# A change to a kernel

A Trainium2 kernel in Tile. Each change is traced through the code before it is run; then its result is given, and at the end why.

## The inputs

From the reference program:

~~~python
D_MODEL = 1024
BATCH = 1
SEQ = 512
DEPTH = 2
DEC_BATCH = 8
DEC_SEQ = 8
PAST_LEN = 4096
PAGE_SIZE = 128
N_EVEN = (DEPTH + 1) // 2
N_ODD = DEPTH // 2
H_A = 4
DK_A = 128
DV_A = 128
W_A = H_A * DV_A
H_B = 4
W_B = D_MODEL // 2
BLK_B = W_B // H_B
LRU_C = 8.0
CONV_W = 4
D_INNER_C = 2 * D_MODEL
P_C = 64
H_C = D_INNER_C // P_C
N_C = 128
G_C = 4
HPG_C = H_C // G_C
CONV_DIM_C = D_INNER_C + 2 * G_C * N_C
IN_C = D_INNER_C + CONV_DIM_C + H_C
IN_EVEN = 2 * H_A * DK_A + 2 * W_A + 2 * W_B
D_FF = -(-8 * D_MODEL // (3 * 256)) * 256
PLE_DIM = 256
CHUNK = 64
EPS = 1e-6
F32 = jnp.float32
kernel_name = 'hgrn2_rglru_mamba2_hybrid_step'
~~~

The reference program's inputs, by name, type and shape:

~~~text
x_prompt: float32 [1, 512, 1024]
x_sample: float32 [8, 8, 1024]
state_hgrn: float32 [1, 8, 4, 128, 128]
state_lru_h: float32 [1, 8, 512]
state_lru_conv: float32 [1, 8, 3, 512]
state_ssm: float32 [1, 8, 32, 64, 128]
state_ssm_conv: float32 [1, 8, 3, 3072]
p_prompt: float32 [2, 1, 512, 256]
p_sample: float32 [2, 8, 8, 256]
g_mix: float32 [2, 1024]
g_ffn: float32 [2, 1024]
g_ple: float32 [2, 1024]
g_final: float32 [1024]
w_even_in: float32 [1, 1024, 3072]
hgrn_lb: float32 [1, 512]
hgrn_gnorm: float32 [1, 512]
lru_conv_w: float32 [1, 4, 512]
lru_conv_b: float32 [1, 512]
lru_wa: float32 [1, 4, 128, 128]
lru_ba: float32 [1, 4, 128]
lru_wx: float32 [1, 4, 128, 128]
lru_bx: float32 [1, 4, 128]
lru_lam: float32 [1, 512]
w_even_out: float32 [1, 1024, 1024]
ssm_in: float32 [1, 1024, 5152]
ssm_conv_w: float32 [1, 4, 3072]
ssm_conv_b: float32 [1, 3072]
ssm_dt_bias: float32 [1, 32]
ssm_a_log: float32 [1, 32]
ssm_d: float32 [1, 32]
ssm_gnorm: float32 [1, 2048]
ssm_out: float32 [1, 2048, 1024]
ffn_w1: float32 [2, 1024, 2816]
ffn_w3: float32 [2, 1024, 2816]
ffn_w2: float32 [2, 2816, 1024]
ple_up: float32 [2, 256, 1024]
ple_gate: float32 [2, 1024, 1024]
~~~

## The kernel

This version passes the check below. Parts that the changes do not touch are left out, as marked.

~~~python
import math
from contextlib import ExitStack
import numpy as np
import concourse.bacc as _bacc
import concourse.bass as bass
import concourse.tile as tile
from concourse import mybir
from concourse._compat import with_exitstack
from concourse.bass_utils import run_bass_kernel_spmd
F = mybir.dt.float32
R = mybir.dt.float32r
I32 = mybir.dt.int32
U8 = mybir.dt.uint8
AF = mybir.ActivationFunctionType
OP = mybir.AluOpType
P = 128
D = 1024
KD = D // P
SEQ = 512
NB = 8
LB = 8
T = SEQ + NB * LB
HF = T // 2
NCH = SEQ // P
EPS = 1e-6
DFF = 2816
NF = DFF // P
CW = 4
LRU_C = 8.0
NH = 4
TP = (CW - 1) + SEQ + NB * (CW - 1 + LB)
TC = TP - (CW - 1)
SB0 = SEQ + CW - 1
SBW = CW - 1 + LB
NG = 4
RAW, WPRE = 2, 3
UPB, UB, YB, EB, ECB, LOOK = 1, 7, 12, 1, 1, 2
OUT_AT = {4: [(0, range(0, 4))], 5: [(0, range(4, 8))], 8: [(1, range(0, 4))], 9: [(1, range(4, 8))],
          12: [(2, range(0, 3))], 13: [(2, range(3, 5))], 14: [(2, range(5, 7))], 15: [(2, range(7, 8)), (3, range(8))]}
GT = [[4 * g, 4 * g + 1, 4 * g + 2, 4 * g + 3, 16 + g, 20 + g] for g in range(NG)]
LEVELS = (64, 32, 16, 8, 4, 2, 1)
def param_table():
    names = [("g_mix", 2 * KD), ("g_ffn", 2 * KD), ("g_ple", 2 * KD), ("g_final", KD), ("lb", 4), ("gnorm", 4),
             ("lcw", 16), ("lcb", 4), ("lba", 4), ("lbx", 4), ("lam", 4), ("scw", 96), ("scb", 24), ("sgn", 16),
             ("sd", 16), ("dtb", 1), ("alog", 1), ("lh0", 4 * NB)]
    off, at = {}, 0
    for n, w in names:
        off[n] = at
        at += w
    return off, at
PAR, NPAR = param_table()
def const_table():
    names = [("ident", P), ("ones", P), ("smask", T), ("tri", P), ("tri8", 64), ("blk", NB), ("vblk", NB), ("sel", 32), ("psel", 64)]
    off, at = {}, 0
    for n, w in names:
        off[n] = at
        at += w
    return off, at
CST, NCST = const_table()
@with_exitstack
def trunk(ctx, tc, a, stop=None):
    nc = tc.nc
    V, S, G, PE = nc.vector, nc.scalar, nc.gpsimd, nc.tensor
    cp = ctx.enter_context(tc.tile_pool(name="const", bufs=1))
    wp = ctx.enter_context(tc.tile_pool(name="weights", bufs=2))
    ac = ctx.enter_context(tc.tile_pool(name="acts", bufs=16))
    tp = ctx.enter_context(tc.tile_pool(name="tmp", bufs=2))
    pm = ctx.enter_context(tc.tile_pool(name="pmm", bufs=2, space=bass.MemoryType.PSUM))
    pq = ctx.enter_context(tc.tile_pool(name="psc", bufs=2, space=bass.MemoryType.PSUM))
    cst = cp.tile([P, NCST], F, name="cst")
    par = cp.tile([P, NPAR], F, name="par")
    x = [cp.tile([P, T], F, name=f"x{k}") for k in range(KD)]
# ... lines 73 to 77 left out
    def c_(name, w, rows=P):
        return cst[:rows, CST[name]:CST[name] + w]
# ... lines 80 to 82 left out
    def pcol(name, i=0, n=1):
        return par[:, PAR[name] + i:PAR[name] + i + n]
    def v2(t):
        return t.rearrange("p (a b) -> p a b", a=2)
    def seqs(t, w):
        return t[:, SEQ:].rearrange("p (b w) -> p b w", w=w)
    def smp_in(up):
        return up[:, SB0:].rearrange("p (b w) -> p b w", w=SBW)
    def smp_out(u):
        return smp_in(u)[:, :, :LB]
    def pad_evac(up, ps, r, buf):
        smp = smp_in(up)
        G.memset(up[:, :3], 0.0)
        G.tensor_copy(smp[:, :, :3], buf.rearrange("p (b w) -> p b w", w=3))
        V.tensor_tensor(up[:, 3:3 + HF], ps[:, 0, :], r[:, :HF], op=OP.mult)
        V.tensor_tensor(up[:, 3 + HF:3 + SEQ], ps[:, 1, :SEQ - HF], r[:, HF:SEQ], op=OP.mult)
        V.tensor_tensor(smp[:, :, 3:], ps[:, 1, SEQ - HF:].rearrange("p (b w) -> p b w", w=LB), seqs(r, LB), op=OP.mult)
    def conv_state(up, out):
        G.tensor_copy(out[:, :3], up[:, SEQ:SEQ + 3])
        G.tensor_copy(out[:, 3:].rearrange("p (b w) -> p b w", w=3), smp_in(up)[:, :, SBW - 3:])
    def tmp(tag, bufs=2, w=T, dt=F):
        return tp.tile([P, w], dt, tag=tag, name=tag, bufs=bufs)
    def bank(name="s", tag="s"):
        return pq.tile([P, 512], F, tag=tag, name=name)
    def split(src, pool, tag, scale=None, n=T, bufs=None):
        hi = pool.tile([P, n], R, tag=tag + "h", name=tag + "h", bufs=bufs)
        lo = pool.tile([P, n], R, tag=tag + "l", name=tag + "l", bufs=bufs)
        if scale is None:
            S.activation(hi, src, AF.Copy)
            V.tensor_tensor(lo, src, hi.bitcast(F), op=OP.subtract)
        else:
            S.activation(hi, src, AF.Copy, scale=scale)
            V.scalar_tensor_tensor(lo, src, scale, hi.bitcast(F), op0=OP.mult, op1=OP.subtract)
        return hi, lo
    def wraw(ap, kt):
        raw = wp.tile([P, 1024], F, tag="raw", name="wraw", bufs=RAW)[:, :kt * P]
        nc.sync.dma_start(raw, ap)
        return raw
    def wsplit(raw, kt, pool, bufs):
        hi = pool.tile([P, 1024], R, tag="whi", name="whi", bufs=bufs)[:, :kt * P]
        lo = pool.tile([P, 1024], R, tag="wlo", name="wlo", bufs=bufs)[:, :kt * P]
        S.activation(hi, raw, AF.Copy)
        V.tensor_tensor(lo, raw, hi.bitcast(F), op=OP.subtract)
        return hi, lo
    def wload(ap, kt):
        return wsplit(wraw(ap, kt), kt, wp, 2)
    def mm_half(ps, wts, acts, s, last_first=False):
        n = len(acts)
        for j, k in enumerate(reversed(range(n)) if last_first else range(n)):
            m = acts[k]
            wh, wl = wts[k // 8]
            cols = slice((k % 8) * P, (k % 8 + 1) * P)
            h, l = (t[s] if isinstance(t, tuple) else t[:, s * HF:(s + 1) * HF] for t in m)
            for i, (w, v) in enumerate(((wh, h), (wh, l), (wl, h))):
                PE.matmul(ps, w[:, cols], v, start=(j == 0 and i == 0), stop=(j == n - 1 and i == 2))
    def wtiles(ap, n):
        return [wload(ap[:, k * P:min(k + 8, n) * P], min(8, n - k)) for k in range(0, n, 8)]
    def gemm(ap, acts, by_half=True, last_first=False):
        ps = pm.tile([P, 2, 512], F, tag="mm", name="mm")
        n = len(acts)
        if not by_half:
            for k0 in range(0, n, 6):
                kt = min(6, n - k0)
                wh, wl = wload(ap[:, k0 * P:(k0 + kt) * P], kt)
                for j in range(kt):
                    k = k0 + j
                    h, l = acts[k]
                    for i, (w, m) in enumerate(((wh, h), (wh, l), (wl, h))):
                        for s in range(2):
                            PE.matmul(ps[:, s, :HF], w[:, j * P:(j + 1) * P], m[:, half(s)],
                                      start=(k == 0 and i == 0), stop=(k == n - 1 and i == 2))
            return ps[:, :, :HF]
        wts = wtiles(ap, n)
        for s in range(2):
            mm_half(ps[:, s, :HF], wts, acts, s, last_first)
        return ps[:, :, :HF]
    def chunk(c):
        return slice(c * P, (c + 1) * P) if c < NCH else slice(SEQ, T)
    def rnorm(accs, n, lo, hi, outs):
        w = hi - lo
        nch = -(-w // P)
        last = w - (nch - 1) * P
        ps = bank("ssq")
# ... lines 166 to 169 left out
        ms = tp.tile([P, nch], F, tag="ms", name="ms")
        y = tp.tile([P, nch], F, tag="ry", name="ry")
        t = tp.tile([P, nch], F, tag="rt", name="rt")
        V.tensor_scalar(ms, ps[:, :nch], 1.0 / n, EPS, op0=OP.mult, op1=OP.add)
        V.tensor_scalar(t.bitcast(I32), ms.bitcast(I32), 1, None, op0=OP.logical_shift_right)
        V.tensor_scalar(y.bitcast(I32), t.bitcast(I32), -1.0, float(0x5F3759DF), op0=OP.mult, op1=OP.add)
        for _ in range(3):
            V.scalar_tensor_tensor(t, y, -0.5, y, op0=OP.mult, op1=OP.mult)
            V.tensor_tensor(t, t, ms, op=OP.mult)
            V.scalar_tensor_tensor(y, t, 1.5, y, op0=OP.add, op1=OP.mult)
        dg = tmp("t1", 2)
        f = nch - 1
        V.tensor_tensor(dg[:, :f * P].rearrange("p (c m) -> p c m", m=P), ident[:, None, :].to_broadcast([P, f, P]),
                        y[:, :f, None].to_broadcast([P, f, P]), op=OP.mult)
        V.tensor_scalar(dg[:, f * P:w], ident[:, P - last:], y[:, f:], None, op0=OP.mult)
        for b0 in range(0, w, 512):
            b1 = min(w, b0 + 512)
            pb = bank("rbc")
            for c0 in range(b0, b1, P):
                c1 = min(w, c0 + P)
                PE.matmul(pb[:, c0 - b0:c1 - b0], ones, dg[:, c0:c1], start=True, stop=True)
            for out, sc in outs:
                S.activation(out[:, lo + b0:lo + b1], pb[:, :b1 - b0], AF.Copy, scale=sc)
    def half(s):
        return slice(s * HF, (s + 1) * HF)
    class XIn:
        def __init__(self, gname=None, gi=0, norm=True):
            self.gname, self.gi, self.norm = gname, gi, norm
            self.parts = [[[None, None], [None, None]] for _ in range(KD)]
            self.r = None
        def cut(self, s, k):
            scale = None if self.gname is None else pcol(self.gname, self.gi + k)
            hi, lo = split(x[k][:, half(s)], ac, "xa", scale=scale, n=HF)
            self.parts[k][0][s], self.parts[k][1][s] = hi, lo
        def half(self, s):
            if self.norm:
                if self.r is None:
                    self.r = tmp("rb", 2)
                acc = tp.tile([P, HF], F, tag="ach", name="ach", bufs=1)
            for k in range(KD):
                self.cut(s, k)
                if self.norm:
                    square_add(acc, x[k][:, half(s)], k == 0)
                if k % 4 == 3:
                    yield
            if self.norm:
                rnorm([acc], D, s * HF, (s + 1) * HF, [(self.r, 1.0)])
        def whole(self):
            self.r = tmp("rb", 2)
            acc = tmp("acc", 1)
            for k in range(KD):
                square_add(acc, x[k], k == 0)
                self.cut(0, k)
            rnorm([acc], D, 0, T, [(self.r, 1.0)])
            for k in range(KD):
                self.cut(1, k)
            return self
        def both(self):
            for s in range(2):
                run(self.half(s))
            return self
        @property
        def acts(self):
            return [(tuple(h), tuple(l)) for h, l in self.parts]
    def run(gen):
        for _ in gen:
            pass
    def square_add(acc, src, first):
        if first:
            S.activation(acc, src, AF.Square)
        else:
            sq = tmp("t2", 2)[:, :src.shape[-1]]
            S.activation(sq, src, AF.Square)
            V.tensor_tensor(acc, acc, sq, op=OP.add)
    def out_proj(w, acts, r=None, by_half=True, last_first=True, ms=range(KD)):
        for m in ms:
            ps = gemm(w[m], acts, by_half, last_first)
            for s in range(2):
                xh, src = x[m][:, half(s)], ps[:, s]
                if r is not None:
                    t = tmp("t1", 2)[:, :HF]
                    V.tensor_tensor(t, src, r[:, half(s)], op=OP.mult)
                    G.tensor_tensor(xh, xh, t, op=OP.add)
                else:
                    V.tensor_tensor(xh, src, xh, op=OP.add)
    def wcols(w, k0, n):
        return [w[m][:, k0 * P:(k0 + n) * P] for m in range(KD)]
    def transpose_chunks(src, dst):
        ps = bank("tr")
        for c in range(NCH):
            PE.transpose(ps[:, chunk(c)], src[:, chunk(c)], ident)
        S.activation(dst[:, :NCH, :], ps.rearrange("p (c m) -> p c m", c=NCH), AF.Copy)
        ps = bank("trs")
        PE.transpose(ps[:64, :P], src[:, SEQ:T], ident)
        S.activation(dst[:64, NCH, :], ps[:64, :P], AF.Copy)
    def even_mixer():
        xin = XIn("g_mix", 0).both()
        acts, r = xin.acts, xin.r
        w_in, w_out = a["w_ein"], a["w_eout"]
        with ExitStack() as es:
            hp = es.enter_context(tc.tile_pool(name="even", bufs=2))
            msk = hp.tile([P, 8, P], U8, tag="msk", name="msk", bufs=1)
            raw = wp.tile([P, 1024], F, tag="raw", name="mraw", bufs=RAW)
            nc.sync.dma_start(raw, a["msk"])
            V.tensor_copy(msk.rearrange("p a b -> p (a b)"), raw)
            lbt = hp.tile([P, 16], F, tag="lbt", name="lbt", bufs=1)
# ... lines 276 to 285 left out
            gn4 = hp.tile([P, NH], F, tag="gn4", name="gn4", bufs=1)
            V.tensor_scalar(gn4, pcol("gnorm", 0, NH), 0.25, None, op0=OP.mult)
            def lru_consts():
                n = 4
                t = hp.tile([P, 40], F, tag="lruc", name="lruc", bufs=1)
# ... lines 291 to 311 left out
            lcv = hp.tile([P, NH, NB * 3], F, tag="lcv", name="lcv", bufs=1)
            nc.sync.dma_start(lcv, a["lc0"])
            lco = hp.tile([P, NH, 27], F, tag="lco", name="lco", bufs=1)
            lho = hp.tile([P, NH, 9], F, tag="lho", name="lho", bufs=1)
            lw = hp.tile([P, 8, P], F, tag="lw", name="lw", bufs=1)
            nc.sync.dma_start(lw, a["w_lru"])
            def lru(i):
                ub = gemm(w_in[20 + i], acts)
                up = hp.tile([P, TP], F, tag="up", name="up", bufs=1)
                pad_evac(up, ub, r, lcv[:, i, :])
                conv_state(up, lco[:, i, :])
                ut = hp.tile([P, TP], F, tag="lu", name="lu", bufs=1)
# ... lines 324 to 328 left out
                def gate(wi, bias):
                    ps = pm.tile([P, 2, 512], F, tag="mm", name="gate")
                    for s in range(2):
                        PE.matmul(ps[:, s, :TC // 2], lw[:, wi, :], u[:, s * (TC // 2):(s + 1) * (TC // 2)],
                                  start=True, stop=True)
                    th = hp.tile([P, TC], F, tag="lt", name="lt", bufs=3)
                    S.activation(v2(th), ps[:, :, :TC // 2], AF.Tanh, bias=bias, scale=0.5)
                    return th
# ... lines 337 to 340 left out
                av = hp.tile([P, TC], F, tag="lt", name="la", bufs=3)
# ... lines 342 to 348 left out
                st = hp.tile([P, 9], F, tag="lst", name="lst", bufs=1)
# ... lines 350 to 360 left out
                yg = hp.tile([P, T], F, tag="yo", name="yo", bufs=8)
# ... lines 362 to 366 left out
            def head(h):
                fz = gemm(w_in[4 + h], acts)
                z = hp.tile([P, T], F, tag="hz", name="hz", bufs=3)
                V.tensor_tensor(v2(z), fz, v2(r), op=OP.mult)
                t1 = hp.tile([P, T], F, tag="ht", name="ht", bufs=2)
                t2 = hp.tile([P, T], F, tag="ht", name="ht2", bufs=2)
# ... lines 373 to 383 left out
                b = hp.tile([P, T], F, tag="hb", name="hb", bufs=3)
# ... lines 385 to 387 left out
                q = hp.tile([P, T], F, tag="hq", name="hq", bufs=3)
# ... lines 389 to 396 left out
                vt = hp.tile([P, 5, P], F, tag="vt", name="vt", bufs=2)
                transpose_chunks(v, vt)
                yield
                am = hp.tile([P, SEQ + 64], F, tag="am", name="am", bufs=2)
                G.memset(am, 0.0)
                def scores(lhs, rhs, li, sample):
                    ps = bank("lev")
                    for c in range(NCH):
                        PE.matmul(ps[:, chunk(c)], lhs[:, chunk(c)], rhs[:, chunk(c)], start=True, stop=True)
                    V.copy_predicated(am[:, :SEQ].rearrange("p (c m) -> p c m", c=NCH),
                                      msk[:, li:li + 1, :].to_broadcast([P, NCH, P]),
                                      ps.rearrange("p (c m) -> p c m", c=NCH))
                    if sample:
                        ps = bank("levs")
                        PE.matmul(ps[:64, :64], lhs[:, SEQ:T], rhs[:, SEQ:T], start=True, stop=True)
                        V.copy_predicated(am[:64, SEQ:], msk[:64, li, :64], ps[:64, :64])
                scores(k, q, 7, True)
                yield
                for li, m in enumerate(LEVELS):
                    w = T if m <= 4 else SEQ
                    nb = w // (2 * m)
                    def lv(t_):
                        return t_[:, :w].rearrange("p (n h m) -> p n h m", h=2, m=m)
                    d = hp.tile([P, T], F, tag="hd", name="hd", bufs=2)
                    mt = hp.tile([P, T], F, tag="hm", name="hm", bufs=2)
# ... lines 422 to 436 left out
                g = hp.tile([P, T], F, tag="yo", name="yo", bufs=8)
# ... lines 438 to 441 left out
                eb = hp.tile([P, T], F, tag="heb", name="heb", bufs=2)
                S.activation(eb, b, AF.Exp)
                G.tensor_tensor(q, q, eb, op=OP.mult)
                d = hp.tile([P, T], F, tag="hd", name="hdk", bufs=2)
# ... lines 446 to 451 left out
                kt = hp.tile([P, 5, P], F, tag="kt", name="kt", bufs=1)
# ... lines 453 to 456 left out
                for c in range(NCH):
# ... lines 458 to 462 left out
                    ns = hp.tile([P, P], F, tag="st", name="st", bufs=2)
# ... lines 464 to 470 left out
                s0 = hp.tile([P, NB, P], F, tag="s0", name="s0", bufs=2)
# ... lines 472 to 477 left out
                vb = hp.tile([64, NB, P], F, tag="vb", name="vb", bufs=1)
# ... lines 479 to 493 left out
                o = hp.tile([P, T], F, tag="ho", name="ho", bufs=1)
# ... lines 495 to 505 left out
            def split_out(os):
                parts = [[split(o[:, half(s)], ac, "xa", n=HF) for s in range(2)] for o in os]
                return [tuple(zip(*p)) for p in parts]
            def proj_b():
                acts_b = split_out(ob)
                for m in range(KD):
                    out_proj(wcols(w_out, 4, 4), acts_b, ms=[m])
                    yield
            for _ in range(3):
                next(heads[0])
            for k in range(NH + 1):
                lev = heads[k] if k < NH else iter(())
                tail = heads[k - 1] if k else iter(())
                fill = [t_ for t_ in (heads[k + 1:k + 2] + lrus[k:k + 1])]
                if k == NH:
                    nc.sync.dma_start(a["lco"], lco)
                    nc.sync.dma_start(a["lho"], lho)
                    fill = [proj_b()]
                todo = [0] * 8 if len(fill) == 1 else [1, 0, 1, 0, 1, 0, 1]
                for i in range(8):
                    if k < NH:
                        next(lev)
                    next(tail, None)
                    if todo:
                        next(fill[todo.pop(0)], None)
            out_proj(wcols(w_out, 0, 4), split_out(oa))
    def odd_mixer(xin):
        acts, r = xin.acts, xin.r
        w_in, w_out = a["w_sin"], a["w_sout"]
        with ExitStack() as es:
            hp = es.enter_context(tc.tile_pool(name="odd", bufs=2))
            kp = hp.tile([P, 137], F, tag="kp", name="kp", bufs=1)
# ... lines 538 to 543 left out
            cpads = [hp.tile([P, 2, 4, 32], F, tag=f"cpad{i}", name="cpad", bufs=1) for i in range(2)]
            for t_ in cpads:
                G.memset(t_, 0.0)
            sel = hp.tile([P, 32], R, tag="sel", name="sel", bufs=1)
            S.activation(sel, c_("sel", 32), AF.Copy)
            pd = gemm(a["w_dt"], acts)
            dt = hp.tile([P, T], F, tag="u", name="dt", bufs=UB)
            V.tensor_tensor(v2(dt), pd, v2(r), op=OP.mult)
            e = tmp("t1", 2)
            u = tmp("t1", 2)
            l = tmp("t2", 2)
            S.activation(e, dt, AF.Abs, bias=pcol("dtb"))
            S.activation(e, e, AF.Exp, scale=-1.0)
            V.tensor_scalar(u, e, 1.0, None, op0=OP.add)
            S.activation(l, u, AF.Ln)
            V.scalar_tensor_tensor(u, u, -1.0, e, op0=OP.add, op1=OP.subtract)
            V.tensor_tensor(l, l, u, op=OP.subtract)
            V.tensor_scalar(dt, dt, pcol("dtb"), 0.0, op0=OP.add, op1=OP.max)
            V.tensor_tensor(dt, dt, l, op=OP.add)
            la = tmp("t2", 2)
            V.tensor_scalar(la, dt, aneg, None, op0=OP.mult)
            cum = hp.tile([P, T], F, tag="u", name="cum", bufs=UB)
            V.tensor_tensor_scan(cum, smask, la, 0.0, op0=OP.mult, op1=OP.add)
            chl = hp.tile([P, T], R, tag="chl", name="chl", bufs=1)
            S.activation(chl, cum, AF.Copy)
            V.tensor_tensor(chl[32:64, :], cum[32:64, :], chl[32:64, :].bitcast(F), op=OP.subtract)
            wd = tmp("t2", 2)
            cp3, wp3 = (t_[:32, :SEQ].rearrange("p (c m) -> p c m", m=P) for t_ in (cum, wd))
            V.tensor_tensor(wp3, cp3[:, :, P - 1:P].to_broadcast([32, NCH, P]), cp3, op=OP.subtract)
            cs3, ws3 = (t_[:32, SEQ:].rearrange("p (c m) -> p c m", m=LB) for t_ in (cum, wd))
            V.tensor_tensor(ws3, cs3[:, :, LB - 1:LB].to_broadcast([32, NB, LB]), cs3, op=OP.subtract)
            S.activation(wd[:32, :], wd[:32, :], AF.Exp)
            tm = hp.tile([P, 3, 5, 32], F, tag="tm", name="tm", bufs=1)
            for i, (src, sc) in enumerate(((dt, 1.0), (cum, 1.0), (wd, 1.0))):
                ps = bank("tmp")
                for c in range(5):
                    cc = chunk(c)
                    n = cc.stop - cc.start
                    PE.transpose(ps[:n, c * 32:(c + 1) * 32], src[:32, cc], ident[:32, :32])
                S.activation(tm[:, i, :NCH, :], ps[:, :P].rearrange("p (c h) -> p c h", h=32), AF.Copy, scale=sc)
                S.activation(tm[:64, i, NCH, :], ps[:64, P:P + 32], AF.Copy, scale=sc)
            dtT, cuT, wT = tm[:, 0], tm[:, 1], tm[:, 2]
            pe_ = hp.tile([P, 2 * P], F, tag="dupb", name="ecp", bufs=1)[:32, :P]
            G.memset(pe_, 0.0)
            G.tensor_copy(pe_.rearrange("p (i w) -> p i w", w=32)[:, :, :16],
                          cum[:32, SEQ:].rearrange("p (i w) -> p i w", w=16))
            S.activation(pe_, pe_, AF.Exp)
            ps = bank("ect")
            PE.transpose(ps[:, :32], pe_, ident[:32, :32])
            ecT = hp.tile([P, 32], F, tag="ecT", name="ecT", bufs=1)
            S.activation(ecT, ps[:, :32], AF.Copy)
            ps = bank("el")
            for c in range(12):
                o = c * P + P - 1 if c < NCH else SEQ + (c - NCH) * LB + LB - 1
                PE.matmul(ps[:, c * 32:(c + 1) * 32], chl[:, o:o + 1].to_broadcast([P, P]), sel, start=True, stop=True)
            el = hp.tile([P, 12, 32], F, tag="el", name="el", bufs=1)
            S.activation(el, ps[:, :384].rearrange("p (c h) -> p c h", h=32), AF.Exp)
            def dup(src, rows=P, f=None, tag="dup"):
                n = 2 if f is None else 1
                tok = src[:rows, SEQ:] if f is None else src[:rows, SEQ + 32 * f:SEQ + 32 * f + 32]
                d = hp.tile([P, n * P], F, tag=tag, name="dup", bufs=1)
                V.tensor_copy(d[:rows].rearrange("p (f d t) -> p f d t", f=n, d=4),
                              tok.rearrange("p (f t) -> p f t", f=n)[:, :, None, :].to_broadcast([rows, n, 4, 32]))
                return d
            dws = hp.tile([P, 2, 32], F, tag="dws", name="dws", bufs=1)
            V.tensor_tensor(wd[:32, SEQ:], dt[:32, SEQ:], wd[:32, SEQ:], op=OP.mult)
            pd = dup(wd, 32, tag="dupb")
            ps = bank("dws")
            for f in range(2):
                PE.transpose(ps[:, f * 32:(f + 1) * 32], pd[:32, f * P:(f + 1) * P], ident[:32, :32])
            S.activation(dws, ps[:, :64].rearrange("p (f h) -> p f h", f=2), AF.Copy)
            def tile_of(tag, bufs, w=T, dt=F):
                return hp.tile([P, w], dt, tag=tag, name=tag, bufs=bufs)
            def unit_tile(dt=F):
                return hp.tile([P, T], dt, tag="u", name="u", bufs=UB)
            def box(tag, bufs, a_, w=P, dt=F):
                return hp.tile([P, a_, w], dt, tag=tag, name=tag, bufs=bufs)
            def conv_tile(i, out, scv, sco):
                ps = gemm(w_in[16 + i], acts)
                up = tile_of("up", UPB, TP)
                pad_evac(up, ps, r, scv)
                conv_state(up, sco)
                u = tile_of("cu", 1, TP)
                uc = u[:, :TC]
                V.tensor_scalar(uc, up[:, :TC], cw[:, i:i + 1], cb_[:, i:i + 1], op0=OP.mult, op1=OP.add)
                for k in range(1, CW):
                    V.scalar_tensor_tensor(uc, up[:, k:k + TC], cw[:, 24 * k + i:24 * k + i + 1], uc, op0=OP.mult, op1=OP.add)
                S.activation(up[:, :TC], uc, AF.Tanh)
                V.scalar_tensor_tensor(out[:, :SEQ], up[:, :SEQ], 1.0, u[:, :SEQ], op0=OP.add, op1=OP.mult)
                V.scalar_tensor_tensor(seqs(out, LB), smp_out(up), 1.0, smp_out(u), op0=OP.add, op1=OP.mult)
            class Group:
                pass
            def bc_conv(g):
                q = Group()
                q.g, q.ya = g, []
                q.scv = hp.tile([P, 6, 24], F, tag="scv", name="scv", bufs=2)
                nc.sync.dma_start(q.scv, a["sc0"][g])
                q.sco = hp.tile([P, 6, 27], F, tag="sco", name="sco", bufs=2)
                q.B = tile_of("bf", 1)
                conv_tile(16 + g, q.B, q.scv[:, 4, :], q.sco[:, 4, :])
                q.C = tile_of("cf", 2)
                conv_tile(20 + g, q.C, q.scv[:, 5, :], q.sco[:, 5, :])
                return q
            def prelude(q):
                g, Bf, Cf = q.g, q.B, q.C
                q.bt = box("bt", 1, NCH)
                ps = bank("tr")
                for c in range(NCH):
                    PE.transpose(ps[:, chunk(c)], Bf[:, chunk(c)], ident)
                S.activation(q.bt, ps.rearrange("p (c m) -> p c m", c=NCH), AF.Copy)
                q.gm = tile_of("gm", 1)
                ps = bank("g")
                for c in range(NCH):
                    PE.matmul(ps[:, chunk(c)], Bf[:, chunk(c)], Cf[:, chunk(c)], start=True, stop=True)
                V.tensor_tensor(q.gm[:, :SEQ].rearrange("p (c m) -> p c m", m=P), ps.rearrange("p (c m) -> p c m", m=P),
                                c_("tri", P)[:, None, :].to_broadcast([P, NCH, P]), op=OP.mult)
                ps = bank("gs")
                PE.matmul(ps[:64, :64], Bf[:, SEQ:], Cf[:, SEQ:], start=True, stop=True)
                V.tensor_tensor(q.gm[:64, SEQ:], ps[:64, :64], c_("tri8", 64, 64), op=OP.mult)
                q.cpad = cpads[g % 2]
                for j in range(2):
                    src = Cf[:, SEQ:].rearrange("p (i j l) -> p j i l", j=2, l=LB)[:, j]
                    G.tensor_copy(q.cpad[:, j, :, j * LB:(j + 1) * LB], src)
                bq = dup(Bf, tag="dupb")
                q.bm = hp.tile([P, 2, 4, P], R, tag="bm", name="bm", bufs=1)
                ps = bank("bts")
                for f in range(2):
                    PE.transpose(ps[:, f * P:(f + 1) * P], bq[:, f * P:(f + 1) * P], ident)
                br = tile_of("br", 1, 2 * P, R)
                S.activation(br, ps[:, :2 * P], AF.Copy)
                V.tensor_tensor(br[64:96], ps[64:96, :2 * P], br[64:96].bitcast(F), op=OP.subtract)
                for f in range(2):
                    G.tensor_tensor(q.bm[:, f], br.bitcast(F)[:, None, f * P:(f + 1) * P].to_broadcast([P, 4, P]),
                                    c_("blk", 4)[:, :, None].to_broadcast([P, 4, P]), op=OP.mult)
            def x_conv(q, m):
                xs = unit_tile()
                conv_tile(4 * q.g + m, xs, q.scv[:, m, :], q.sco[:, m, :])
                if m == 3:
                    nc.sync.dma_start(a["sco"][q.g], q.sco)
                return xs
            def z_gate(q, m):
                pz = gemm(w_in[4 * q.g + m], acts)
                zt = unit_tile()
                V.tensor_tensor(v2(zt), pz, v2(r), op=OP.mult)
                th = tmp("t1", 2)
                S.activation(th, zt, AF.Tanh, scale=0.5)
                V.scalar_tensor_tensor(zt, th, 1.0, zt, op0=OP.add, op1=OP.mult)
                return zt
            def scan(q, m, xs, sz):
                h0 = q.g * 8 + 2 * m
                hs = slice(h0, h0 + 2)
                u = 4 * q.g + m
                def chd(t_):
                    return t_.rearrange("p c (h q) -> p c h q", q=64)
                def hb(t3, c, rows=P):
                    n = c.stop - c.start
                    return t3[:rows, c, hs][:, :, :, None].to_broadcast([rows, n, 2, 64])
                s0 = box("s0", 2, NB)
                nc.sync.dma_start(s0, a["ss0"][u])
                pt = bank("xt").rearrange("p (c m) -> p c m", m=P)
                for c in range(NCH):
                    PE.transpose(pt[:, c, :], xs[:, chunk(c)], ident)
                xd = box("xd", 2, 5)
                V.tensor_tensor(chd(xd[:, :NCH]), chd(pt), hb(dtT, slice(0, NCH)), op=OP.mult)
                xh = box("xh", 1, NCH)
                G.tensor_tensor(chd(xh), chd(xd[:, :NCH]), hb(wT, slice(0, NCH)), op=OP.mult)
                pt = bank("xts").rearrange("p (c m) -> p c m", m=P)
                PE.transpose(pt[:64, 0, :], xs[:, SEQ:], ident)
                dx = dup(xs)
                for f in range(2):
                    PE.transpose(pt[:, 1 + f, :], dx[:, f * P:(f + 1) * P], ident)
                V.tensor_tensor(chd(xd[:64, NCH:]), chd(pt[:64, :1]), hb(dtT, slice(NCH, NCH + 1), 64), op=OP.mult)
                xf = box("xf", 1, 2)
                V.tensor_tensor(chd(xf), chd(pt[:, 1:3]), hb(dws, slice(0, 2)), op=OP.mult)
                xr = box("xr", 2, 2, P, R)
                S.activation(xr, xf, AF.Copy)
                V.tensor_tensor(xr[32:64], xf[32:64], xr[32:64].bitcast(F), op=OP.subtract)
                pd = bank("ds").rearrange("p (c m) -> p c m", m=P)
                for c in range(NCH):
# ... lines 723 to 725 left out
                for c in range(1, NCH):
                    for j in range(2):
                        o = slice(64 * j, 64 * j + 64)
                        V.scalar_tensor_tensor(st[:, c, o], st[:, c - 1, o], el[:, c, h0 + j:h0 + j + 1], pd[:, c, o],
                                               op0=OP.mult, op1=OP.add)
                nc.sync.dma_start(a["ssp"][:, h0 * 64:(h0 + 2) * 64], st[:, NCH - 1, :])
                yield
                yi = bank("yi")
                for b in range(NB):
# ... lines 735 to 737 left out
                V.tensor_tensor(chd(ys), chd(yi[:, None, :P]), ecT[:, None, hs][:, :, :, None].to_broadcast([P, 1, 2, 64]),
                                op=OP.mult)
                G.tensor_tensor(chd(s0), chd(s0), hb(el, slice(NCH, NCH + NB)), op=OP.mult)
                for f in range(2):
                    ps = bank("us").rearrange("p (j m) -> p j m", m=P)
                    for j in range(4):
                        PE.matmul(ps[:, j, :], q.bm[:, f, j, :], xr[:, f, :], start=True, stop=True)
                    V.tensor_tensor(s0[:, 4 * f:4 * f + 4], s0[:, 4 * f:4 * f + 4], ps, op=OP.add)
                nc.sync.dma_start(a["sss"][u], s0)
                es = hp.tile([64, 2, 64], F, tag="es", name="es", bufs=2)
                ps = bank("cbs")
                for j in range(2):
                    PE.matmul(ps[:64, j * 64:(j + 1) * 64], sel[:, h0 + j:h0 + j + 1].to_broadcast([P, 64]), chl[:, SEQ:],
                              start=True, stop=True)
                for j in range(2):
                    S.activation(es[:, j, :], ps[:64, j * 64:(j + 1) * 64], AF.Relu, bias=cuT[:64, NCH, h0 + j:h0 + j + 1],
# ... lines 754 to 756 left out
                E = box("E", EB, 2, SEQ)
                Ec = box("Ec", ECB, 2, SEQ - P)
                for j in range(2):
                    h = h0 + j
                    cb = bank("cb")
                    PE.matmul(cb, sel[:, h:h + 1].to_broadcast([P, P]), chl[:, :SEQ], start=True, stop=True)
                    for c in range(NCH):
                        S.activation(E[:, j, chunk(c)], cb[:, chunk(c)], AF.Relu, bias=cuT[:, c, h:h + 1], scale=-1.0)
                    S.activation(Ec[:, j, :], cb[:, P:], AF.Exp)
                S.activation(E, E, AF.Exp, scale=-1.0)
                V.tensor_tensor(E, E, q.gm[:, None, :SEQ].to_broadcast([P, 2, SEQ]), op=OP.mult)
                G.tensor_tensor(Ec, Ec, q.C[:, None, P:SEQ].to_broadcast([P, 2, SEQ - P]), op=OP.mult)
                rows = [slice(64 * j, 64 * j + 64) for j in range(2)]
                yq = bank("yq", "o")
                PE.matmul(yq[:, :64], ys[:, 0, :], c_("psel", 64), start=True, stop=False)
                for j in range(2):
                    PE.matmul(yq[rows[j], :64], xd[:64, NCH, rows[j]], es[:, j, :], start=False, stop=True)
                yp = bank("yp", "o")
                for c in range(NCH):
                    for j in range(2):
                        PE.matmul(yp[rows[j], chunk(c)], xd[:, c, rows[j]], E[:, j, chunk(c)], start=True, stop=(c == 0))
                    for j in range(2 if c else 0):
                        PE.matmul(yp[rows[j], chunk(c)], st[:, c - 1, rows[j]], Ec[:, j, chunk(c - 1)], start=False, stop=True)
                sd = pcol("sd", u)
                y = xs
                V.scalar_tensor_tensor(y[:, :SEQ], y[:, :SEQ], sd, yp, op0=OP.mult, op1=OP.add)
                V.scalar_tensor_tensor(y[:, SEQ:], y[:, SEQ:], sd, yq[:, :64], op0=OP.mult, op1=OP.add)
                G.tensor_tensor(y, y, sz, op=OP.mult)
                scale = sgh[:, u:u + 1]
                last = q.g == NG - 1
                if last:
                    q.ya.append(tuple(zip(*[split(y[:, half(s)], ac, "xa", scale=scale, n=HF) for s in range(2)])))
                else:
                    hi, lo = (hp.tile([P, T], R, tag="ya", name="ya", bufs=YB) for _ in range(2))
                    S.activation(hi, y, AF.Copy, scale=scale)
                    q.ya.append((hi, lo))
                if m == 0:
                    q.acc = tmp("acc", 1)
                    S.activation(q.acc, y, AF.Square)
                else:
                    sq = tmp("t2", 2)
                    S.activation(sq, y, AF.Square)
                    V.tensor_tensor(q.acc, q.acc, sq, op=OP.add)
                if not last:
                    V.scalar_tensor_tensor(lo, y, scale, hi.bitcast(F), op0=OP.mult, op1=OP.subtract)
            def group_norm(q):
                q.rg = tmp("rb", 2)
                rnorm([q.acc], 4 * 512, 0, T, [(q.rg, 1.0)])
            def group_out(q, ms):
                out_proj(wcols(w_out, 4 * q.g, 4), q.ya, q.rg, ms=ms)
            groups, xs, zs = {}, {}, {}
            units = 4 * NG
            def feed(u):
                if u < units and u not in xs:
                    if u % 4 == 0:
                        groups[u // 4] = bc_conv(u // 4)
                    xs[u] = x_conv(groups[u // 4], u % 4)
            def gate(u):
                if u < units:
                    zs[u] = z_gate(groups[u // 4], u % 4)
            for u in range(LOOK):
                feed(u)
            prelude(groups[0])
            gate(0)
            for u in range(units):
                q = groups[u // 4]
                if u % 4 == 0 and u:
                    prelude(q)
                sc = scan(q, u % 4, xs[u], zs[u])
                next(sc)
                if u % 4 == 0 and u:
                    group_norm(groups[u // 4 - 1])
                for _ in sc:
                    pass
                if u == units - 1:
                    group_norm(q)
                feed(u + LOOK)
                gate(u + 1)
                for g_, ms in OUT_AT.get(u, []):
                    group_out(groups[g_], ms)
    def ffn(i):
        xin = XIn("g_ffn", i * KD).whole()
        acts, r = xin.acts, xin.r
        w1, w3, w2 = a["w1"][i], a["w3"][i], a["w2"][i]
        with tc.tile_pool(name=f"ffn{i}", bufs=11) as hp:
            for part in range(2):
                hs = []
                for f in range(part * 11, part * 11 + 11):
                    p1 = gemm(w1[f], acts)
                    u = tmp("t1", 2)
                    V.tensor_tensor(v2(u), p1, v2(r), op=OP.mult)
                    s = tmp("t2", 2)
                    S.activation(s, u, AF.Silu)
                    p3 = gemm(w3[f], acts)
                    V.tensor_tensor(s, s, r, op=OP.mult)
                    V.tensor_tensor(v2(s), p3, v2(s), op=OP.mult)
                    hs.append(split(s, hp, "h"))
                out_proj(wcols(w2, part * 11, 11), hs, by_half=False)
    def ple_up(i, hp):
        pa = []
        for k in range(2):
            pt = tmp("t1", 2)
            nc.sync.dma_start(pt, a["pT"][i][:, k, :])
            pa.append(split(pt, hp, "pa", bufs=2))
        ev = [[hp.tile([P, 2, HF], F, tag="ev", name="ev", bufs=8) for _ in range(KD // 2)] for _ in range(2)]
        for m in range(KD):
            pe = gemm(a["wup"][i][m], pa)
            for s in range(2):
                S.activation(ev[s][m // 2][:, m % 2, :], pe[:, s], AF.Copy, scale=0.5)
        return ev
    def ple(i, ha, ev, after):
        with tc.tile_pool(name=f"pleb{i}", bufs=KD - WPRE) as hb:
            acts = XIn(norm=False).both().acts
            wts = []
            for m in range(KD):
                raw = wraw(a["wg"][i][m], KD)
                wts.append([wsplit(raw, KD, *((ha, WPRE) if m < WPRE else (hb, KD - WPRE)))])
            def chain(s, acc):
                r = tmp("rb", 2)
                rnorm([acc[:, :HF], acc[:, HF:]], D, s * HF, (s + 1) * HF, [(r, 1.0)])
                yield
                for m in range(KD):
                    v = ev[s][m // 2][:, m % 2, :]
                    eng = G if m % 2 else V
                    eng.tensor_tensor(v, v, r[:, half(s)], op=OP.mult)
                    xs_ = x[m][:, half(s)]
                    V.scalar_tensor_tensor(xs_, v, pcol("g_ple", i * KD + m), xs_, op0=OP.mult, op1=OP.add)
                yield from after(s)
            prev = iter(())
            for s in range(2):
                acc = tmp("acc", 1)
                for j in range(KD // 2):
                    pg = pm.tile([P, 2, 512], F, tag="mm", name="mmg")
                    for q in range(2):
                        mm_half(pg[:, q, :HF], wts[2 * j + q], acts, s)
                    th = tmp("t2", 2)
                    v = ev[s][j]
                    S.activation(v2(th), pg[:, :, :HF], AF.Tanh, scale=0.5)
                    V.scalar_tensor_tensor(v, v2(th), 1.0, v, op0=OP.add, op1=OP.mult)
                    square_add(acc, v.rearrange("p a b -> p (a b)"), j == 0)
                    next(prev, None)
                run(prev)
                prev = chain(s, acc)
            run(prev)
    def final(s):
        acc = tp.tile([P, HF], F, tag="ach", name="ach", bufs=1)
        for k in range(KD):
            square_add(acc, x[k][:, half(s)], k == 0)
        yield
        r = tmp("rb", 2)
        rnorm([acc], D, s * HF, (s + 1) * HF, [(r, 1.0)])
        yield
        for k in range(KD):
            xs_ = x[k][:, half(s)]
            V.scalar_tensor_tensor(xs_, xs_, pcol("g_final", k), r[:, half(s)], op0=OP.mult, op1=OP.mult)
            nc.sync.dma_start(a["yT"][:, k, half(s)], xs_)
    def dump():
        for k in range(KD):
            nc.sync.dma_start(a["yT"][:, k, :], x[k])
    mid = XIn("g_mix", KD)
    for i, mixer, after in ((0, even_mixer, mid.half), (1, lambda: odd_mixer(mid), final)):
# ... lines 918 to 920 left out
        with tc.tile_pool(name=f"plea{i}", bufs=WPRE) as ha:
# ... lines 922 to 928 left out
def tilew(w):
    k, m = w.shape
    return np.ascontiguousarray(w.reshape(k // P, P, m // P, P).transpose(2, 1, 0, 3)).reshape(m // P, P, k)
def fm(v):
    return np.ascontiguousarray(v.T.reshape(-1, P, v.shape[0]).transpose(1, 0, 2))
def cols(v):
    return np.asarray(v).reshape(-1, P).T
def consts():
# ... lines 937 to 951 left out
        same = i[:, None] // (2 * w) == i[None, :] // (2 * w)
        m[:, li, :] = same & (i[:, None] // w % 2 == 0) & (i[None, :] // w % 2 == 1)
    m[:, 7, :] = np.eye(P)
    return c, m.reshape(P, -1)
def pack(i):
    i = {k: np.asarray(v) for k, v in i.items()}
    cst, msk = consts()
    par = np.zeros((P, NPAR), np.float32)
    def put(name, v):
        par[:, PAR[name]:PAR[name] + v.shape[1]] = v
# ... lines 962 to 974 left out
    put("dtb", cols(np.tile(i["ssm_dt_bias"][0], 4)))
    put("alog", cols(np.tile(i["ssm_a_log"][0], 4)))
    put("lh0", i["state_lru_h"][0].reshape(NB, NH, P).transpose(2, 1, 0).reshape(P, -1))
    m = {"cst": cst, "msk": msk, "par": par}
    m["xT"] = fm(np.concatenate([i["x_prompt"][0], i["x_sample"].reshape(-1, D)]))
    m["pT"] = np.stack([fm(np.concatenate([i["p_prompt"][l, 0], i["p_sample"][l].reshape(-1, 256)])) for l in range(2)])
    m["w_ein"] = tilew(i["w_even_in"][0])
    m["w_eout"] = tilew(i["w_even_out"][0])
    m["w_lru"] = np.ascontiguousarray(np.concatenate([i["lru_wa"][0], i["lru_wx"][0]]).transpose(1, 0, 2))
    for n, s in (("w1", "ffn_w1"), ("w3", "ffn_w3"), ("w2", "ffn_w2"), ("wup", "ple_up"), ("wg", "ple_gate")):
        m[n] = np.stack([tilew(i[s][l]) for l in range(2)])
    m["hg0"] = np.ascontiguousarray(i["state_hgrn"][0].transpose(1, 2, 0, 3))
    m["lc0"] = np.ascontiguousarray(i["state_lru_conv"][0].reshape(NB, 3, NH, P).transpose(3, 2, 0, 1)).reshape(P, NH, 24)
    m["w_sin"] = tilew(i["ssm_in"][0][:, :5120])
    m["w_dt"] = tilew(np.tile(i["ssm_in"][0][:, 5120:], (1, 4)))[0]
    m["w_sout"] = tilew(i["ssm_out"][0])
    m["ss0"] = np.ascontiguousarray(i["state_ssm"][0].reshape(NB, 4 * NG, P, P).transpose(1, 3, 0, 2))
    m["sc0"] = np.ascontiguousarray(i["state_ssm_conv"][0].reshape(NB, 3, 24, P).transpose(3, 2, 0, 1)).reshape(P, 24, 24)
    m["sc0"] = np.stack([m["sc0"][:, GT[g]] for g in range(NG)])
    return m
OUTS = {"yT": (P, KD, T), "hgp": (NH, P, P), "hgs": (NH, P, NB, P), "lco": (P, NH, 27), "lho": (P, NH, 9),
        "ssp": (P, 2048), "sss": (4 * NG, P, NB, P), "sco": (NG, P, 6, 27)}
def kernel(**inputs):
    m = pack(inputs)
    nc = _bacc.Bacc("TRN2", target_bir_lowering=False, num_devices=1)
    aps = {n: nc.dram_tensor(n, v.shape, mybir.dt.from_np(v.dtype), kind="ExternalInput").ap() for n, v in m.items()}
    for n, s in OUTS.items():
        aps[n] = nc.dram_tensor(n, s, F, kind="ExternalOutput").ap()
    with tile.TileContext(nc, schedule_with_timeline_sim=True) as tc:
        trunk(tc, aps)
    o = run_bass_kernel_spmd(nc, [m], core_ids=[0]).results[0]
    y = np.ascontiguousarray(o["yT"].transpose(2, 1, 0)).reshape(T, D)
    c = np.ascontiguousarray
    hgs = c(o["hgs"].transpose(2, 0, 1, 3))[None]
    lh = c(o["lho"].transpose(2, 1, 0)).reshape(1 + NB, 512)
    lc = c(o["lco"].reshape(P, NH, 1 + NB, 3).transpose(2, 3, 1, 0)).reshape(1 + NB, 3, 512)
    ssp = c(o["ssp"].reshape(P, 32, 64).transpose(1, 2, 0))[None, None]
    sss = c(o["sss"].reshape(4 * NG, P, NB, 2, 64).transpose(2, 0, 3, 4, 1)).reshape(1, NB, 32, 64, P)
    sc = np.empty((P, 24, 27), np.float32)
    for g in range(NG):
        sc[:, GT[g]] = o["sco"][g]
    sc = c(sc.reshape(P, 24, 1 + NB, 3).transpose(2, 3, 1, 0)).reshape(1 + NB, 3, 3072)
    return (y[None, :SEQ], y[SEQ:].reshape(NB, LB, D), o["hgp"][None, None], hgs, lh[None, :1], lh[None, 1:],
            lc[None, :1], lc[None, 1:], ssp, sss, sc[None, :1], sc[None, 1:])
~~~

## The check

Each version is built for the chip and then run in the instruction-level simulator with its race detector on. The run must end, and the outputs must be finite and agree with the reference within bounds. A version can fail by a data race, a semaphore race, a deadlock, NaN or inf, wrong values, a read of memory that it has not written, or a refusal by the build. The simulator fills memory that was never written with NaN and refuses most reads of bytes that still belong to an earlier tile. Tile gives a tile its slot at its first write; tiles of one tag take their slots in the order in which the code first writes them, while other ready work may be reordered; a deadlock over slots is found when the kernel is built. The race detector takes semaphore waits and drains, with what follows from them, as order. Queue order serves between TensorE's matmuls and transposes, except in the row-tile case below; on another engine it does not order a compute instruction's write after an earlier compute instruction's read, whatever the distance. It also counts as data races, when nothing orders them, two engines on one PSUM bank and 32-partition quadrant, reads included; two matmuls from different row tiles of one tiling mode into one bank and quadrant; and two Pool instructions in which different Q7 cores both read or both write the same 16 partitions, the cores being counted from each operand's start partition. A wait on an engine's compute instruction covers its earlier compute instructions. Most reads of SBUF or PSUM bytes last written under another tensor's name are refused, padding included.

## Change 1, to the kernel above

~~~diff
--- before.py
+++ after.py
@@ -33,9 +33,10 @@
 SB0 = SEQ + CW - 1
 SBW = CW - 1 + LB
 NG = 4
-RAW, WPRE = 2, 3
-UPB, UB, YB, EB, ECB, LOOK = 1, 7, 12, 1, 1, 2
-OUT_AT = {4: [(0, range(0, 4))], 5: [(0, range(4, 8))], 8: [(1, range(0, 4))], 9: [(1, range(4, 8))],
+RAW, WPRE, POOL_LO = 2, 3, 1
+UPB, XSB, SZB, YB, EB, ECB, LOOK, GLOOK = 1, 4, 3, 10, 1, 1, 2, 0
+PIPE = [(0, 1), (1, 2), (0, 1)]
+OUT_AT = {4: [(0, range(8))], 8: [(1, range(8))],
           12: [(2, range(0, 3))], 13: [(2, range(3, 5))], 14: [(2, range(5, 7))], 15: [(2, range(7, 8)), (3, range(8))]}
 GT = [[4 * g, 4 * g + 1, 4 * g + 2, 4 * g + 3, 16 + g, 20 + g] for g in range(NG)]
 LEVELS = (64, 32, 16, 8, 4, 2, 1)
@@ -122,7 +123,8 @@
         hi = pool.tile([P, 1024], R, tag="whi", name="whi", bufs=bufs)[:, :kt * P]
         lo = pool.tile([P, 1024], R, tag="wlo", name="wlo", bufs=bufs)[:, :kt * P]
         S.activation(hi, raw, AF.Copy)
-        V.tensor_tensor(lo, raw, hi.bitcast(F), op=OP.subtract)
+        eng = G if kt == 4 and POOL_LO else V
+        eng.tensor_tensor(lo, raw, hi.bitcast(F), op=OP.subtract)
         return hi, lo
     def wload(ap, kt):
         return wsplit(wraw(ap, kt), kt, wp, 2)
@@ -152,7 +154,10 @@
                             PE.matmul(ps[:, s, :HF], w[:, j * P:(j + 1) * P], m[:, half(s)],
                                       start=(k == 0 and i == 0), stop=(k == n - 1 and i == 2))
             return ps[:, :, :HF]
-        wts = wtiles(ap, n)
+        return gemm_w(wtiles(ap, n), acts, last_first, ps)
+    def gemm_w(wts, acts, last_first=False, ps=None):
+        if ps is None:
+            ps = pm.tile([P, 2, 512], F, tag="mm", name="mm")
         for s in range(2):
             mm_half(ps[:, s, :HF], wts, acts, s, last_first)
         return ps[:, :, :HF]
@@ -547,7 +552,7 @@
             sel = hp.tile([P, 32], R, tag="sel", name="sel", bufs=1)
             S.activation(sel, c_("sel", 32), AF.Copy)
             pd = gemm(a["w_dt"], acts)
-            dt = hp.tile([P, T], F, tag="u", name="dt", bufs=UB)
+            dt = hp.tile([P, T], F, tag="sz", name="dt", bufs=SZB)
             V.tensor_tensor(v2(dt), pd, v2(r), op=OP.mult)
             e = tmp("t1", 2)
             u = tmp("t1", 2)
@@ -562,7 +567,7 @@
             V.tensor_tensor(dt, dt, l, op=OP.add)
             la = tmp("t2", 2)
             V.tensor_scalar(la, dt, aneg, None, op0=OP.mult)
-            cum = hp.tile([P, T], F, tag="u", name="cum", bufs=UB)
+            cum = hp.tile([P, T], F, tag="sz", name="cum", bufs=SZB)
             V.tensor_tensor_scan(cum, smask, la, 0.0, op0=OP.mult, op1=OP.add)
             chl = hp.tile([P, T], R, tag="chl", name="chl", bufs=1)
             S.activation(chl, cum, AF.Copy)
@@ -614,8 +619,6 @@
             S.activation(dws, ps[:, :64].rearrange("p (f h) -> p f h", f=2), AF.Copy)
             def tile_of(tag, bufs, w=T, dt=F):
                 return hp.tile([P, w], dt, tag=tag, name=tag, bufs=bufs)
-            def unit_tile(dt=F):
-                return hp.tile([P, T], dt, tag="u", name="u", bufs=UB)
             def box(tag, bufs, a_, w=P, dt=F):
                 return hp.tile([P, a_, w], dt, tag=tag, name=tag, bufs=bufs)
             def conv_tile(i, out, scv, sco):
@@ -676,20 +679,20 @@
                     G.tensor_tensor(q.bm[:, f], br.bitcast(F)[:, None, f * P:(f + 1) * P].to_broadcast([P, 4, P]),
                                     c_("blk", 4)[:, :, None].to_broadcast([P, 4, P]), op=OP.mult)
             def x_conv(q, m):
-                xs = unit_tile()
+                xs = tile_of("xs", XSB)
                 conv_tile(4 * q.g + m, xs, q.scv[:, m, :], q.sco[:, m, :])
                 if m == 3:
                     nc.sync.dma_start(a["sco"][q.g], q.sco)
                 return xs
             def z_gate(q, m):
                 pz = gemm(w_in[4 * q.g + m], acts)
-                zt = unit_tile()
+                zt = tile_of("sz", SZB)
                 V.tensor_tensor(v2(zt), pz, v2(r), op=OP.mult)
                 th = tmp("t1", 2)
                 S.activation(th, zt, AF.Tanh, scale=0.5)
                 V.scalar_tensor_tensor(zt, th, 1.0, zt, op0=OP.add, op1=OP.mult)
                 return zt
-            def scan(q, m, xs, sz):
+            def scan(q, m, xs):
                 h0 = q.g * 8 + 2 * m
                 hs = slice(h0, h0 + 2)
                 u = 4 * q.g + m
@@ -744,6 +747,7 @@
                         PE.matmul(ps[:, j, :], q.bm[:, f, j, :], xr[:, f, :], start=True, stop=True)
                     V.tensor_tensor(s0[:, 4 * f:4 * f + 4], s0[:, 4 * f:4 * f + 4], ps, op=OP.add)
                 nc.sync.dma_start(a["sss"][u], s0)
+                yield
                 es = hp.tile([64, 2, 64], F, tag="es", name="es", bufs=2)
                 ps = bank("cbs")
                 for j in range(2):
@@ -766,6 +770,7 @@
                 S.activation(E, E, AF.Exp, scale=-1.0)
                 V.tensor_tensor(E, E, q.gm[:, None, :SEQ].to_broadcast([P, 2, SEQ]), op=OP.mult)
                 G.tensor_tensor(Ec, Ec, q.C[:, None, P:SEQ].to_broadcast([P, 2, SEQ - P]), op=OP.mult)
+                yield
                 rows = [slice(64 * j, 64 * j + 64) for j in range(2)]
                 yq = bank("yq", "o")
                 PE.matmul(yq[:, :64], ys[:, 0, :], c_("psel", 64), start=True, stop=False)
@@ -781,7 +786,7 @@
                 y = xs
                 V.scalar_tensor_tensor(y[:, :SEQ], y[:, :SEQ], sd, yp, op0=OP.mult, op1=OP.add)
                 V.scalar_tensor_tensor(y[:, SEQ:], y[:, SEQ:], sd, yq[:, :64], op0=OP.mult, op1=OP.add)
-                G.tensor_tensor(y, y, sz, op=OP.mult)
+                G.tensor_tensor(y, y, zs[u], op=OP.mult)
                 scale = sgh[:, u:u + 1]
                 last = q.g == NG - 1
                 if last:
@@ -817,21 +822,26 @@
             for u in range(LOOK):
                 feed(u)
             prelude(groups[0])
-            gate(0)
+            for u in range(1 + GLOOK):
+                gate(u)
+            scans = {}
+            def step(u, n):
+                if u >= units:
+                    return
+                if u not in scans:
+                    if u % 4 == 0 and u:
+                        prelude(groups[u // 4])
+                    scans[u] = scan(groups[u // 4], u % 4, xs[u])
+                for _ in range(n):
+                    next(scans[u], None)
+            step(0, 2)
             for u in range(units):
-                q = groups[u // 4]
-                if u % 4 == 0 and u:
-                    prelude(q)
-                sc = scan(q, u % 4, xs[u], zs[u])
-                next(sc)
-                if u % 4 == 0 and u:
-                    group_norm(groups[u // 4 - 1])
-                for _ in sc:
-                    pass
-                if u == units - 1:
-                    group_norm(q)
+                for du, n in PIPE:
+                    step(u + du, n)
+                if u % 4 == 3:
+                    group_norm(groups[u // 4])
                 feed(u + LOOK)
-                gate(u + 1)
+                gate(u + 1 + GLOOK)
                 for g_, ms in OUT_AT.get(u, []):
                     group_out(groups[g_], ms)
     def ffn(i):
@@ -855,12 +865,15 @@
     def ple_up(i, hp):
         pa = []
         for k in range(2):
-            pt = tmp("t1", 2)
+            pt = wp.tile([P, 1024], F, tag="raw", name="pt", bufs=RAW)[:, :T]
             nc.sync.dma_start(pt, a["pT"][i][:, k, :])
             pa.append(split(pt, hp, "pa", bufs=2))
         ev = [[hp.tile([P, 2, HF], F, tag="ev", name="ev", bufs=8) for _ in range(KD // 2)] for _ in range(2)]
         for m in range(KD):
-            pe = gemm(a["wup"][i][m], pa)
+            if m % 4 == 0:
+                wh, wl = wload(a["wup"][i][m // 4], 8)
+            o = slice((m % 4) * 2 * P, (m % 4 + 1) * 2 * P)
+            pe = gemm_w([(wh[:, o], wl[:, o])], pa)
             for s in range(2):
                 S.activation(ev[s][m // 2][:, m % 2, :], pe[:, s], AF.Copy, scale=0.5)
         return ev
@@ -983,6 +996,7 @@
     m["w_lru"] = np.ascontiguousarray(np.concatenate([i["lru_wa"][0], i["lru_wx"][0]]).transpose(1, 0, 2))
     for n, s in (("w1", "ffn_w1"), ("w3", "ffn_w3"), ("w2", "ffn_w2"), ("wup", "ple_up"), ("wg", "ple_gate")):
         m[n] = np.stack([tilew(i[s][l]) for l in range(2)])
+    m["wup"] = np.ascontiguousarray(m["wup"].reshape(2, 2, 4, P, 2 * P).transpose(0, 1, 3, 2, 4)).reshape(2, 2, P, 8 * P)
     m["hg0"] = np.ascontiguousarray(i["state_hgrn"][0].transpose(1, 2, 0, 3))
     m["lc0"] = np.ascontiguousarray(i["state_lru_conv"][0].reshape(NB, 3, NH, P).transpose(3, 2, 0, 1)).reshape(P, NH, 24)
     m["w_sin"] = tilew(i["ssm_in"][0][:, :5120])
~~~

### Trace

1. The hunks, in order.
 - Constants: UB=7 becomes XSB=4 and SZB=3; YB goes 12→10; POOL_LO=1, GLOOK=0 and PIPE are new; OUT_AT puts all eight output tiles of groups 0 and 1 at u=4 and u=8.
 - `wsplit`: for kt==4 the low part moves to GpSimd (tags raw, whi, wlo).
 - `gemm`: its half loop moves into `gemm_w` (tag mm).
 - `dt`, `cum`: tag u→sz. `unit_tile` is removed; `x_conv` takes tag xs, `z_gate` takes tag sz.
 - `scan`: parameter sz is dropped, two more yields are added, and `zs[u]` is read late.
 - The unit loop: `step`, a software pipeline; `group_norm` moves to u%4==3.
 - `ple_up`: pt moves from t1 to raw; wup is loaded four output tiles at a time.
 - `pack`: wup is re-laid as (2,2,128,1024).

2. `eng = G if kt == 4 and POOL_LO else V`. kt is 4 only where a GEMM has four K-tiles: `wcols(w_out, …, 4)` in both mixers. FFN w2 goes 6 then 5; ple and the input projections use 8. raw, hi and lo are all SBUF, so GpSimd's lack of a PSUM port does not matter. A float32r output from GpSimd already occurs in `G.tensor_tensor(q.bm[:, f], …)`. All operands start at partition 0, so core k stays on partitions 16k..16k+15. lo then reaches PE, raw is refilled by DMA, and hi is written by S; these are cross-engine edges on tile accesses that Tile tracks. It is an fp32 subtract, so values are the same.

3. `return gemm_w(wtiles(ap, n), acts, last_first, ps)`. The arguments line up with `(wts, acts, last_first, ps)`. ps is passed in, so mm is not allocated twice. start/stop still come from `mm_half`.

4. wup layout. ple_up is 256×1024, so tilew gives (8,128,256) and the stack (2,8,128,256). `reshape(2, 2, 4, P, 2 * P).transpose(0, 1, 3, 2, 4)` gives (layer, m//4, p, m%4, 256), then 1024 columns. The kernel reads `o = slice((m % 4) * 2 * P, …)`: m=0 takes 0:256, m=3 takes 768:1024, and m=4 reloads with m//4=1 and takes 0:256. In `mm_half`, k=0,1 use wts[0] and columns 0:128 and 128:256 of that slice. wload with kt=8 fills all 1024 columns. All right.

5. `pt = wp.tile([P, 1024], …tag="raw"…)[:, :T]`. The DMA writes 576 columns and split reads `pt` with n=T=576, so no unwritten byte is read. Two raw slots carry k=0 and k=1; each is freed by its S and V reads. The pa outputs have two slots per tag for two values of k. The wup raw comes third in code order, after those reads.

6. Space: xs+sz is 7 slots of 2304 B, as u was; ya loses two slots. pt leaves t1, whose width others set, and raw keeps its 4096 B. No growth.

7. Does sz clash with dt and cum? They take slots 0 and 1, and zs0 takes slot 2. zs1 is written at the end of iteration 0 and wants a slot of dt or cum. Last reads: dt in `V.tensor_tensor(wd[:32, SEQ:], dt…)`, cum in the pe_ copy and the tm transposes; chl and cuT are copies. None depends on zs, so the slots come free.

8. The generator count. Yields stand after ssp, after sss and after Ec, giving four segments. `step(0, 2)` runs segments 1 and 2 of unit 0. Iteration 0: segment 3 of unit 0, segments 1–2 of unit 1, segment 4 of unit 0. Iteration 7: segment 3 of 7, prelude(2) and segments 1–2 of 8, segment 4 of 7. Iteration 15: segment 3, `step(16)` returns, segment 4 ends at StopIteration, absorbed by `next(…, None)`. Every segment runs once.

9. Are dictionary entries there in time? xs[u+1] is fed in iteration u-1, and xs[0], xs[1] before the loop. groups[1] is made by feed(4) in iteration 2, before prelude(1) in iteration 3. Inside scan, u is the local `4 * q.g + m`, and zs[u] was set by gate(u) at the end of iteration u-1.

10. Does prelude(g+1), now ahead of segment 4 of the group's last unit, overwrite something? gm has one slot; its reader `V.tensor_tensor(E, E, q.gm…)` is in segment 3, already written. q.C is read in segment 3 and cf has two slots. bm is read in segment 2. bt is one slot; its reader lies in lines left out, between the ds bank and the first yield, hence in segment 1, also earlier. B has one slot, read only in prelude. cpad alternates. Segment 4 reads ys, xd, es, E, Ec, st, xs and zs, none of them group-wide, and from m==1 on the group's `q.acc`, which prelude does not write.

11. Tiles crossing units: xd has two slots and es two. E and Ec have one each, but segment 3 of u+1 comes after segment 4 of u. s0 and xr are done in segment 2. st and ys are allocated in lines left out, with unseen slot counts. Suppose one slot each: st(u+1) or ys(u+1) must wait for yp or yq of unit u, which stand later in the code. Do those depend on unit u+1? They use "o" banks, which only segment 4 takes, and data from segments 1–3 of unit u. A held "s" bank (ds or yi) does not stop them, and t2, ya and acc are not taken by segments 1–2. Ready work may go ahead, so one slot would cost time, not a cycle.

12. ya. Unit 4 writes its pair in iteration 4 before `group_out` of group 0: 8+2=10=YB. All eight output tiles follow in the same iteration and free eight. Unit 5's pair comes later. At u=8 it is again 10. Units 12–15 use the acts pool, so group 2's eight stay alone. Closed exactly at the limit.

13. The last group is the tightest place: `split(y[:, half(s)], ac, "xa", …)` in unit 12 needs slots of xah and xal. All 16 of each hold the mixer's acts, which gate(15), in iteration 14, still reads. So unit 12's split waits for gate(15), with xs12 held. Can gate(15) be reached? xs12, xs13, xs14 and xs15 make four, equal to XSB. For sz: zs13, zs14 and zs15 make three, and zs12 is released by `G.tensor_tensor(y, y, zs[u]…)`, which precedes the split. t1, mm and whi users in between (group 2's output tiles) need group 2's ya and rg only. sq in t2 reads y, not hi/lo. So feed(15) and gate(15) proceed, acts are freed, and the splits follow. No cycle.

14. rb has two slots: the mixer's r and one rg. rg0 is taken at u=3 and last read at u=4; rg1 at 7 and 8; rg2 at 11 and up to 15. rg3 is taken at u=15 before `(2, range(7,8))`, but r's last reader is gate(15) in iteration 14, so r's slot serves. acc, one slot: group_norm(g) at u=4g+3 precedes the next group's m==0 write in segment 4.

15. PSUM: mm 2×2 banks, s 2 and o 2 make 8, unchanged. No bank lives across a yield: xt, xts and ds end in segment 1, yi and us in segment 2, cbs and cb in segment 3. Their readers on V or S separate the reuses, so the new order brings no two engines or row tiles together in a bank.

16. Weighing: no fault was found. The riskiest accesses are unit 12's splits against the held acts, closed by XSB=4 with the zs12 read ahead of the split, and ya at exactly 10, closed by `{4: [(0, range(8))], 8: [(1, range(8))]`. The slot counts of st and ys are unseen but not decisive. A deadlock over slots would be the most likely failure; the forecast is a pass.

Verdict before the run: it passes the check (chance of passing: 87 in 100).

### Result

The version passed the check.

## Why change 1 passed

A near version deadlocked:

~~~text
DeadlockException: Deadlock detected!
Tile s0_10839 (needed by I-10840, InstDMACopy from kernel.py::701) is waiting for a slot of tag 's0' (without tag= or offset=, a tile's tag is its name) of pool 'odd' (bufs=2); all of that tag's slots are held by s0_10010, s0_10294.
Tile bts_10002 (needed by I-10003, InstMatmult from kernel.py::670) is waiting for a slot of tag 's' of pool 'psc' (bufs=2); all of that tag's slots are held by g_9988, gs_9994.
Tile gm_9987 (needed by I-9993, InstTensorTensor from kernel.py::657) is waiting for a slot of tag 'gm' (without tag= or offset=, a tile's tag is its name) of pool 'odd' (bufs=1); all of that tag's slots are held by gm_8938.
[cut]
~~~

From that version to this one (the hunks that bear on the fault; 4 others are left out):

~~~diff
--- before.py
+++ after.py
@@ -34,7 +34,7 @@
 SBW = CW - 1 + LB
 NG = 4
-RAW, WPRE = 2, 3
+RAW, WPRE, POOL_LO = 2, 3, 1
 UPB, XSB, SZB, YB, EB, ECB, LOOK, GLOOK = 1, 4, 3, 10, 1, 1, 2, 0
-PIPE = [(1, 1), (0, 1), (1, 1), (0, 1)]
+PIPE = [(0, 1), (1, 2), (0, 1)]
 OUT_AT = {4: [(0, range(8))], 8: [(1, range(8))],
           12: [(2, range(0, 3))], 13: [(2, range(3, 5))], 14: [(2, range(5, 7))], 15: [(2, range(7, 8)), (3, range(8))]}
~~~

The place where it could most easily have broken is the single `gm` slot at a group boundary. `step` runs `prelude(groups[u // 4])` before the first segment of units 4, 8 and 12, and prelude writes a new `gm`. The old group's last reader, `V.tensor_tensor(E, E, q.gm[:, None, :SEQ]…)`, is in segment 3 of unit 3, 7 or 11. `PIPE = [(0, 1), (1, 2), (0, 1)]` issues that segment first, so the old slot can come free.

The near version had `PIPE = [(1, 1), (0, 1), (1, 1), (0, 1)]`. At u=3 prelude came ahead of segment 3. The message shows `gm_9987` waiting for `gm_8938`, and `bts_10002` waiting for 's' banks held by `g_9988` and `gs_9994`, whose readers write that `gm`. The old `gm` reader needs E, and E needs `cb` from tag 's', first written after `bts` in code order. That closes the cycle; that the units are 3 and 4 is likely, since the message names only tiles. `s0_10839` is likely downstream.

The deciding rule is that tiles of one tag get slots in the order in which the code first writes them, as the check states, and keep them until their last use is done, which fits the message. The printed `POOL_LO` line touches none of these tiles; the four other differing hunks are not printed, and `PIPE` alone was not run.

On a chip. No chip run of this version is shown, and a pass in the simulator leaves that open.

The trace in hindsight. The forecast was right. Step 10 decided it: the `gm` reader "is in segment 3, already written" when prelude runs. It did not follow the 's' banks that complete the cycle, and step 16 ranked the unit 12 splits and `ya` above this place.

One false detail: step 9 says `zs[u]` "was set by gate(u) at the end of iteration u-1"; `zs[0]` is set before the loop by `for u in range(1 + GLOOK)`. The conclusion stands.

Recounted and right: `ya` 8+2=10, four `xs`, three `sz`, eight PSUM banks, four segments per unit.

Step 11 on `st` and `ys`, and step 10 on the reader of `bt`, rested on left-out lines. The pass settles those doubts for slot deadlock in the build, along with steps 12 to 14.

To carry over. When scan segments of neighbouring units are interleaved, check for each one-slot tile whether its old reader stands in code before the new write and, where it does not, whether that reader needs data, a slot or a bank that must wait for that write.
